# A change to a kernel

A Trainium2 kernel in Tile. Each change is traced through the code before it is run; then its result is given, and at the end why.

## The inputs

From the reference program:

~~~python
D_MODEL = 1024
BATCH = 1
SEQ = 512
DEPTH = 1
D_MIX = D_MODEL
HEAD_DIM = 64
RWKV_HEADS = 6
D_RWKV = RWKV_HEADS * HEAD_DIM
DECAY_LORA = 64
AAA_LORA = 64
GATE_LORA = 128
RWKV_LNX_EPS = 64e-5
MOBA_HEADS = 6
D_MOBA = MOBA_HEADS * HEAD_DIM
MOBA_BLOCK = 256
MOBA_TOPK = 3
MOBA_QCHUNK = 32
GMLP_GROUPS = 4
D_GMLP = GMLP_GROUPS * HEAD_DIM
GMLP_CHUNK = 128
D_FF = ((8 * D_MODEL // 3 + 255) // 256) * 256
NORM_EPS = 1e-6
A_COLS = 3 * D_RWKV + DECAY_LORA + AAA_LORA + GATE_LORA
B_COLS = 3 * D_MOBA
C_COLS = 2 * D_GMLP
D_IN = A_COLS + B_COLS + C_COLS
kernel_name = "hymba_rwkv7_moba_gmlp_block"
_first_inputs = setup_inputs
_narrow_inputs = setup_inputs
~~~

The reference program's inputs, by name, type and shape:

~~~text
x: float32 [1, 512, 1024]
pre_mix_g: float32 [1, 1024]
w_in: float32 [1, 1024, 3072]
rwkv_mu: float32 [1, 1408]
rwkv_w0: float32 [1, 384]
rwkv_w2: float32 [1, 64, 384]
rwkv_a0: float32 [1, 384]
rwkv_a2: float32 [1, 64, 384]
rwkv_g2: float32 [1, 128, 384]
rwkv_k_k: float32 [1, 384]
rwkv_k_a: float32 [1, 384]
rwkv_r_k: float32 [1, 6, 64]
rwkv_lnx_g: float32 [1, 384]
rwkv_lnx_b: float32 [1, 384]
gmlp_ln_g: float32 [1, 256]
gmlp_ln_b: float32 [1, 256]
gmlp_w_s: float32 [1, 4, 128, 128]
gmlp_b_s: float32 [1, 4, 128]
w_out: float32 [1, 1024, 1024]
post_mix_g: float32 [1, 1024]
pre_ffn_g: float32 [1, 1024]
w_ffn_in: float32 [1, 1024, 5632]
w_ffn_out: float32 [1, 2816, 1024]
post_ffn_g: float32 [1, 1024]
~~~

## The kernel

This version passes the check below. Parts that the changes do not touch are left out, as marked.

~~~python
import math
from contextlib import ExitStack
import concourse.bass as bass
import concourse.tile as tile
from concourse import mybir
from concourse._compat import with_exitstack
F32 = mybir.dt.float32
F32R = mybir.dt.float32r
BF = mybir.dt.bfloat16
AF = mybir.ActivationFunctionType
OP = mybir.AluOpType
AX = mybir.AxisListType
S = 512
D = 1024
KB = D // 128
NB = S // 128
HD = 64
DR = 384
NP = 3
CH = 64
NC = S // CH
FF = 2816
# ... lines 23 to 29 stand in the diff
NEG = -1.0e30
PRI_W = 20000
PRI_R = 4000
C1 = -0.5 * math.exp(-0.5)
GELU_C = math.sqrt(2.0 / math.pi)
class Order:
    def __init__(self, tc):
        self.tc, self.t, self.side, self.events = tc, 0.0, [], {}
    def spend(self, cols, dt):
        self.t += max(0.42 * cols, 107.0) if dt == F32R else 0.84 * cols if dt == F32 else 0.42 * cols
    def signal(self, name, after=0.0):
        self.events[name] = self.t + after
    def add(self, gen, rank, high=0):
        self.side.append([rank, len(self.side), 0.0, gen, high])
        self.side.sort(key=lambda s: s[:2])
# ... lines 45 to 47 left out
        with self.tc.high_priority(offset=s[4]):
# ... lines 49 to 53 left out
    def pump(self):
        while True:
            s = next((s for s in self.side if self.when(s) <= self.t), None)
            if s is None:
                return
            self.step(s)
    def until(self, name=None):
        self.pump()
        while self.side if name is None else name not in self.events:
            s = min(self.side, key=self.when)
            assert self.when(s) < math.inf, (name, [x[2] for x in self.side])
            self.t = max(self.t, self.when(s))
            self.pump()
        if name is not None:
            self.t = max(self.t, self.events[name])
            self.pump()
@with_exitstack
def block_kernel(ctx: ExitStack, tc: tile.TileContext, x, pre_mix_g, w_in, rwkv_mu, rwkv_w0, rwkv_w2,
# ... lines 72 to 76 left out
    od = Order(tc)
    class pe:
        @staticmethod
        def matmul(out_, lhsT, rhs, **kw):
            n = 1
            for e in rhs.shape[1:]:
                n *= e
            od.spend(n, rhs.dtype)
            return nc.tensor.matmul(out_, lhsT, rhs, **kw)
        @staticmethod
        def transpose(out_, in_, idn):
            od.spend(in_.shape[0], F32)
            return nc.tensor.transpose(out_, in_, idn)
    ctx.enter_context(tc.manual_schedule(engines={mybir.EngineType.PE}))
    const = ctx.enter_context(tc.tile_pool(name="const", bufs=1))
    wpool = ctx.enter_context(tc.tile_pool(name="wpool", bufs=2))
    ps = ctx.enter_context(tc.tile_pool(name="ps", bufs=1, space=bass.MemoryType.PSUM))
    def bank(name, bufs):
        return ps.tile([128, 512], F32, name=name, bufs=bufs)
# ... lines 96 to 106 stand in the diff
    out_rows = out[0].rearrange("(t p) d -> p t d", p=128)
    def ct(shape, name, dt=F32):
        return const.tile(shape, dt, name=name)
    def brow(ap, n, parts=128):
        return bass.AP(tensor=ap.tensor, offset=ap.offset, ap=[[0, parts], [1, n]])
    def w_load(src, ks, c0, nc_):
        n = (ks.stop - ks.start + (ks.step or 1) - 1) // (ks.step or 1) * nc_
        t = wpool.tile([128, 1024], F32, name="wf")[:, :n]
# ... lines 115 to 117 left out
    wspool = ctx.enter_context(tc.tile_pool(name="wsplit", bufs=2))
    class Feed:
        def __init__(self, specs, pools=(wspool,), on_pool=(), halve=False):
            self.specs, self.pools, self.on_pool, self.halve = specs, pools, on_pool, halve
            self.pos, self.ready = 0, []
        def load(self):
            i = self.pos
            self.pos += 1
            return i, w_load(*self.specs[i])
        def split(self, it):
            i, t = it
            sp_ = self.pools[i % len(self.pools)]
            h = sp_.tile([128, 1024], F32R, name="wh")[:, :t.shape[1]]
            l = sp_.tile([128, 1024], F32R, name="wl")[:, :t.shape[1]]
            n = t.shape[1]
            eng = pool if i in self.on_pool else dve
            cuts = [slice(0, n)] if not self.halve else [slice(0, n // 2), slice(n // 2, n)]
            for c in cuts:
                act.activation(h[:, c], t[:, c], AF.Copy)
            for c in cuts:
                eng.tensor_tensor(l[:, c], t[:, c], h[:, c].bitcast(F32), op=OP.subtract)
            self.ready.append((h, l))
        def next(self):
            with tc.high_priority(offset=PRI_W):
                if not self.ready:
                    self.split(self.load())
                return self.ready.pop(0)
    def fm_cols(c0):
        return (w_in[0], slice(0, 8), c0, 128)
# ... lines 147 to 159 stand in the diff
    ident = ct([128, 128], "ident")
    pool.memset(ident, 1.0)
    pool.affine_select(out=ident, in_=ident, pattern=[[1, 128]], compare_op=OP.is_equal, fill=0.0,
                       base=0, channel_multiplier=-1)
    mhalf = ct([128, 32], "mhalf")
    pool.memset(mhalf, -0.5)
    h1 = const.tile([128, KB, S], F32R, name="bigh")
    l1 = const.tile([128, KB, S], F32R, name="bigl")
# ... lines 168 to 182 stand in the diff
        rows_in(11, rwkv_w0[0], 3)
        rows_in(14, rwkv_a0[0], 3)
        rows_in(17, rwkv_k_k[0], 3)
        rows_in(20, rwkv_k_a[0], 3)
        rows_in(23, rwkv_r_k[0].rearrange("h d -> (h d)"), 3)
        rows_in(26, rwkv_lnx_g[0], 3)
        rows_in(29, rwkv_lnx_b[0], 3)
# ... lines 190 to 242 stand in the diff
        return keep.tile(shape, dt, name=name)
    half = kt([128, 6], "half")
    dve.tensor_scalar(half, cols[:, W0:W0 + 6], 0.5, None, op0=OP.mult)
    kah = kt([128, 3], "kah")
# ... lines 247 to 254 stand in the diff
    pool.memset(onesbd[64:128, 64:128], 1.0)
    cbd = kt([128, 128], "cbd")
    pool.tensor_scalar(cbd, onesbd, -1.0 / HD, 0.0, op0=OP.mult, op1=OP.add)
    pool.tensor_tensor(cbd, cbd, ident, op=OP.add)
    hsel = kt([128, 2], "hsel")
# ... lines 260 to 262 left out
    hselm = kt([128, 2], "hselm")
    pool.tensor_scalar(hselm, hsel, 1.0 / HD, 0.0, op0=OP.mult, op1=OP.add)
    cmask = kt([128, NC, CH], "cmask")
    pool.memset(cmask, 1.0)
    pool.memset(cmask[:, :, 0:1], 0.0)
    pmask = kt([128, 2, CH], "pmask")
    pool.memset(pmask, 1.0)
    for h in range(2):
        r = slice(64 * h, 64 * h + 64)
        pool.affine_select(out=pmask[r, 0, :], in_=pmask[r, 0, :], pattern=[[1, CH]], compare_op=OP.is_gt,
# ... lines 273 to 282 stand in the diff
                       channel_multiplier=1)
    identb = kt([128, 128], "identb", BF)
    dve.tensor_copy(identb, ident)
    lora = kt([128, DR], "lora")
    act.dma_start(lora[0:64, :], rwkv_w2[0])
    act.dma_start(lora[64:128, :], rwkv_a2[0])
    g2 = kt([128, DR], "g2")
    act.dma_start(g2, rwkv_g2[0])
    att = ph1.enter_context(tc.tile_pool(name="att", bufs=1))
    ar = keep.tile([128, NP, NC, 2, CH], F32, name="ar")
    bkt = keep.tile([128, NP * NC, 128], F32, name="bkt")
# ... lines 294 to 300 stand in the diff
    u2 = att.tile([128, 2, S], F32, name="u2")
    vt = att.tile([128, NB, DR], F32, name="vt")
# ... lines 303 to 316 stand in the diff
    VT = [kT[:, p, :] for p in range(NP)]
# ... lines 318 to 324 stand in the diff
    def dense_fm():
        wh, wl = feed.next()
        wh = wh.rearrange("p (k c) -> p k c", k=KB)
        wl = wl.rearrange("p (k c) -> p k c", k=KB)
        p = acc()
        for k in range(KB):
            pe.matmul(p, wh[:, k], h1[:, k], start=(k == 0), stop=False)
            pe.matmul(p, wh[:, k], l1[:, k], start=False, stop=False)
            pe.matmul(p, wl[:, k], h1[:, k], start=False, stop=(k == KB - 1))
            if k < KB - 1:
                od.pump()
        return p
    def dense_tm(units, n, per, banks):
        ps_ = [f() for f in banks]
        nk = KB // units
        for i in range(units):
            wh, wl = feed.next()
            wh = wh.rearrange("p (k c) -> p k c", k=nk)
            wl = wl.rearrange("p (k c) -> p k c", k=nk)
            for t in range(NB):
                tk = slice(128 * t, 128 * t + 128)
                p = ps_[t // per][:, n * (t % per):n * (t % per) + n]
                for kk in range(nk):
                    k = nk * i + kk
                    pe.matmul(p, h1[:, k, tk], wh[:, kk], start=(k == 0 and t % per == 0), stop=False,
                              skip_group_check=True)
                    pe.matmul(p, h1[:, k, tk], wl[:, kk], start=False, stop=False, skip_group_check=True)
                    pe.matmul(p, l1[:, k, tk], wh[:, kk], start=False, stop=(k == KB - 1), skip_group_check=True)
# ... lines 353 to 362 stand in the diff
        return pr.tile([128, S], F32, name=name, bufs=bufs)
    HR = [slice(0, 64), slice(64, 128)]
    ens, tas, k2s, rxs = {}, {}, {}, {}
    def decay(p):
        pc_ = slice(128 * p, 128 * p + 128)
        ep = eps_[p % 2]
        pz = sb()
        pe.matmul(pz, lora[0:64, pc_], wdad[0:64, :], start=True, stop=True)
        pa = sb()
        pe.matmul(pa, lora[64:128, pc_], wdad[64:128, :], start=True, stop=True)
        ld = pt2("ld", 1)
        act.activation(ld, pz, AF.Tanh, bias=half[:, p:p + 1], scale=0.5)
        tas[p] = ta = pt2("ta")
        act.activation(ta, pa, AF.Tanh, bias=half[:, 3 + p:4 + p], scale=0.5)
        dve.tensor_scalar(ld, ld, C1, C1, op0=OP.mult, op1=OP.add)
        lc = pt2("lc", 1)
        dve.tensor_tensor_scan(lc, cmask.rearrange("p c s -> p (c s)"), ld, 0.0, op0=OP.mult, op1=OP.add)
        act.activation(ep[:, :, 1:], v3(lc), AF.Exp)
        ens[p] = en = pt2("en")
        act.activation(en, lc, AF.Exp, scale=-1.0)
        pool.tensor_scalar(pcc[:, p, :], ep[:, :, CH], 1.0, 0.0, op0=OP.mult, op1=OP.add)
    def norms():
        yield "wdad"
        for p in range(NP):
            if p == 2:
                yield "pairs0"
# ... lines 389 to 397 stand in the diff
            rn = pr.tile([128, 8], F32, name="rn", bufs=2)
            dve.tensor_scalar(rn, pn[:, 0:8], 1e-24, None, op0=OP.max)
            pool.tensor_tensor(rn, rn, mhalf[:, 0:8], op=OP.pow)
            rxs[p] = rx = pt2("rx")
            act.copy(rx.rearrange("p (a i) -> p a i", a=8), rn.unsqueeze(2).to_broadcast([128, 8, 64]))
# ... lines 403 to 409 stand in the diff
            yield "norm%d" % p
            pr_ = ob()
            for t in range(NB):
                pe.transpose(pr_[:, 128 * t:128 * t + 128], rxs[p][:, 128 * t:128 * t + 128], ident)
            ta, ep, en, k2 = tas[p], eps_[p % 2], ens[p], k2s[p]
            kn = pt2("kn", 1)
            dve.scalar_tensor_tensor(kn, KT[p], cols[:, KK + p:KK + p + 1], pr_, op0=OP.mult, op1=OP.mult)
            dve.scalar_tensor_tensor(ar[:, p, :, 0, :], v3(kn), -1.0, ep[:, :, 0:CH], op0=OP.mult, op1=OP.mult)
            dve.scalar_tensor_tensor(kn, kn, 0.5, en, op0=OP.mult, op1=OP.mult)
            bk = pr.tile([128, NC, 2, CH], F32, name="bk", bufs=2)
            for h in range(2):
                q = HR[h]
                pool.tensor_tensor(bk[q, :, 1 - h, :], v3(k2[q]), v3(en[q]), op=OP.mult)
                dve.scalar_tensor_tensor(bk[q, :, h, :], v3(ta[q]), 1.0, v3(kn[q]), op0=OP.add, op1=OP.mult)
            yield 4000.0
            yield "r%d" % p
            r = RT[p]
# ... lines 427 to 433 stand in the diff
                                  ar[HR[h], p, 4 * cg + c].rearrange("p a s -> p (a s)"), start=True, stop=True)
                for h in range(2):
                    u = NC * p + 4 * cg
                    dve.tensor_tensor(p4[:, u:u + 4, h].rearrange("p c a s -> p c (a s)"),
                                      pp[h].rearrange("p (c a) -> p c a", c=4),
# ... lines 439 to 442 left out
            dve.scalar_tensor_tensor(RKT[p], r, cols[:, RK + p:RK + p + 1], k2, op0=OP.mult, op1=OP.mult)
            yield 2800.0
            for cg in range(2):
                pt = yb()
# ... lines 447 to 471 left out
    st_ = {}
    def inverse():
        yield "pairs2"
        prep.close()
        so = sol.enter_context(tc.tile_pool(name="sol", bufs=1))
        st_["tt"] = tt = so.tile([128, NP * NC, CH], F32, name="tt")
        st_["rn"] = so.tile([128, 24], F32, name="rn2")
        st_["y"] = so.tile([128, NP, S], F32, name="y")
# ... lines 480 to 483 left out
        st_["at2"] = sol.enter_context(tc.tile_pool(name="att2", bufs=1))
# ... lines 485 to 498 left out
        for k in range(1, 31):
# ... lines 500 to 503 left out
            dve.tensor_tensor(ta[:, k + 1:, :k], ta[:, k + 1:, :k], tv, op=OP.add)
# ... lines 505 to 508 left out
        for h in range(2):
            for b in range(2):
                q = slice(64 * h + 32 * b, 64 * h + 32 * b + 32)
                (act.copy if b else dve.tensor_copy)(tt[q, :, 32 * b:32 * b + 32], tc_[q, :NP * NC, :])
# ... lines 513 to 519 stand in the diff
                    pe.matmul(px[64 * h + 32:64 * h + 64, 32 * i:32 * i + 32], p4[64 * h:64 * h + 32, u, h, 0, 32:64],
                              tr[64 * h:64 * h + 32, u, :], start=True, stop=True)
            for h in range(2):
                q = slice(64 * h + 32, 64 * h + 64)
                (dve.tensor_copy if h else act.copy)(xo[q, 12 * hf:12 * hf + 12, :],
                                                     px[q, 0:384].rearrange("p (u s) -> p u s", s=32))
            yield 600.0
        p4v = p4.rearrange("p (a c) h g s -> p a c h g s", a=NP)
        for cs in (slice(0, 2), slice(2, NC)):
            for h in range(2):
                for p in range(NP):
                    e = (pool, act)[h] if cs.start == 0 else pool
                    if e is act:
                        act.copy(p4v[HR[h], p, cs, h, 0, :], ar[HR[h], p, cs, 0, :])
                    else:
                        pool.tensor_scalar(p4v[HR[h], p, cs, h, 0, :], ar[HR[h], p, cs, 0, :], 1.0, 0.0,
                                           op0=OP.mult, op1=OP.add)
        for h in range(2):
# ... lines 538 to 544 stand in the diff
                    q = slice(64 * h + 32, 64 * h + 64)
                    pe.matmul(px[64 * h:64 * h + 32, 32 * i:32 * i + 32], xo[q, u, :], tc_[q, u, :],
                              start=True, stop=True)
            for h in range(2):
                q = slice(64 * h, 64 * h + 32)
                (dve.tensor_copy if h else act.copy)(tt[q, 12 * hf:12 * hf + 12, 32:64],
                                                     px[q, 0:384].rearrange("p (u s) -> p u s", s=32))
            yield 600.0
    def chain():
        yield "values"
        tt, y = st_["tt"], st_["y"]
        for c in range(NC):
# ... lines 557 to 583 left out
            if c < NC - 1:
# ... lines 585 to 589 left out
                for h in range(2):
                    dve.tensor_tensor(sv[HR[h], :, c + 1, h, :], pX[HR[h], 0:192].rearrange("p (a b) -> p a b", a=NP),
                                      w[HR[h]], op=OP.add)
# ... lines 593 to 596 left out
                              start=False, stop=True, skip_group_check=True)
            act.copy(y[:, :, 64 * c:64 * c + 64], pY[:, 0:192].rearrange("p (a b) -> p a b", a=NP))
            if c % 4 == 3:
                od.signal("y%d" % (c // 4), 700.0)
            yield t0 + L_X - od.t
    def rwkv_out(th):
        yield "y%d" % th
        y, sq, rx = st_["y"], st_["sq"], st_["rx"]
        rn = st_["rn"][:, 12 * th:12 * th + 12]
# ... lines 606 to 612 stand in the diff
                          start=True, stop=True)
        dve.tensor_scalar(rn, pn[:, 0:12], 64e-5, None, op0=OP.add)
        pool.tensor_tensor(rn, rn, mhalf[:, 0:12], op=OP.pow)
        act.copy(rx.rearrange("p a (b i) -> p (a b) i", i=64), rn.unsqueeze(2).to_broadcast([128, 12, 64]))
# ... lines 617 to 623 stand in the diff
                pe.transpose(pt[:, 128 * t:128 * t + 128], rx[:, p, 128 * t:128 * t + 128], ident)
            pe.matmul(pg, g2[:, 128 * p:128 * p + 128], sg[:, tk], start=True, stop=True)
            z = y[:, p, tk]
            dve.scalar_tensor_tensor(z, z, cols[:, LG + p:LG + p + 1], pt, op0=OP.mult, op1=OP.mult)
            dve.scalar_tensor_tensor(z, z, cols[:, LB + p:LB + p + 1], bb[:, p, tk], op0=OP.add, op1=OP.add)
            dve.tensor_tensor(z, z, pg, op=OP.mult)
            yield 600.0
        yield "dense"
        for p in range(NP):
            z = y[:, p, tk]
            act.copy(mh[:, p, tk], z)
            dve.tensor_tensor(ml[:, p, tk], z, mh[:, p, tk].bitcast(F32), op=OP.subtract)
        od.signal("rwkv%d" % th)
    def rwkv():
        yield from products()
        yield from inverse()
        yield from chain()
    pos = {}
    def head(pair, hh):
        yield "qk%d" % pair
        yield "sol"
        yield "vt"
        if pair:
# ... lines 647 to 653 stand in the diff
            pe.matmul(s[:, n - 128:n], identb, negm, start=False, stop=True, skip_group_check=True)
            mx = att.tile([128, 4], F32, name="mx%d" % hh, bufs=2)
            dve.tensor_reduce(mx[:, 0:1], s[:, :n], axis=AX.X, op=OP.max)
            dve.tensor_scalar(mx[:, 1:2], mx[:, 0:1], -0.125, None, op0=OP.mult)
# ... lines 658 to 678 stand in the diff
        yield "head%d" % (2 * pair + 1)
        act.copy(qT[:, pair, :], pos[pair])
        od.signal("att%d" % pair)
        yield "dense"
        to_mix(3 + pair, qT[:, pair, :])
        od.signal("mix%d" % (3 + pair))
    def to_mix(kb, src):
        act.copy(mh[:, kb, :], src)
        dve.tensor_tensor(ml[:, kb, :], src, mh[:, kb, :].bitcast(F32), op=OP.subtract)
    zg = kT
    gt = att.tile([128, S], F32, name="gt", bufs=1)
    def gelu2(p, dst, t1):
        act.activation(t1, p, AF.Square)
        dve.tensor_scalar(t1, t1, 0.044715, 1.0, op0=OP.mult, op1=OP.add)
        dve.tensor_tensor(t1, t1, p, op=OP.mult)
        act.activation(t1, t1, AF.Tanh, scale=GELU_C)
        dve.scalar_tensor_tensor(dst, t1, 1.0, p, op0=OP.add, op1=OP.mult)
    def gmlp_norm():
        st = att.tile([128, 8], F32, name="st")
        for t in range(NB):
            act.activation(gt[:, 0:256], vg[:, t, :], AF.Copy, accum_out=st[:, t:t + 1])
            dve.tensor_scalar(st[:, t:t + 1], st[:, t:t + 1], 1.0 / 256, None, op0=OP.mult)
            dve.tensor_scalar(vg[:, t, :], vg[:, t, :], st[:, t:t + 1], None, op0=OP.subtract)
            act.activation(gt[:, 0:256], vg[:, t, :], AF.Square, scale=1.0 / 16, accum_out=st[:, 4 + t:5 + t])
        dve.tensor_scalar(st[:, 4:8], st[:, 4:8], 4e-6, None, op0=OP.add)
        pool.tensor_tensor(st[:, 4:8], st[:, 4:8], mhalf[:, 0:4], op=OP.pow)
        for t in range(NB):
            dve.scalar_tensor_tensor(vg[:, t, :], vg[:, t, :], st[:, 4 + t:5 + t], lng, op0=OP.mult, op1=OP.mult)
        dve.tensor_tensor(vg, vg, lnb.unsqueeze(1).to_broadcast([128, NB, 256]), op=OP.add)
    def gmlp():
# ... lines 709 to 715 stand in the diff
                    pe.matmul(pg[HR[h], 128 * t:128 * t + 128], vg[:, t, 64 * g:64 * g + 64], wst[:, g, :],
                              start=True, stop=True)
            dve.tensor_tensor(zg[:, gp, :].rearrange("p (t c) -> p t c", t=NB), pg.rearrange("p (t c) -> p t c", t=NB),
                              bsb[:, gp, :].unsqueeze(1).to_broadcast([128, NB, 128]), op=OP.add)
# ... lines 720 to 722 left out
            dve.scalar_tensor_tensor(u2[:, gp, :], u2[:, gp, :], 0.5, zg[:, gp, :], op0=OP.mult, op1=OP.mult)
        yield "dense"
        for gp in range(2):
# ... lines 726 to 739 stand in the diff
    od.add(values(), 2, PRI_R)
    for th in range(2):
        od.add(rwkv_out(th), 3, PRI_R)
    for b in range(3):
        for hh in range(2):
# ... lines 745 to 752 stand in the diff
                pe.transpose(pw[:, 128 * g:128 * g + 128], wsr[:, g, :], ident)
            dve.tensor_tensor(wst, pw.rearrange("p (g t) -> p g t", g=4),
                              tri.unsqueeze(1).to_broadcast([128, 4, 128]), op=OP.mult)
    od.until("pairs2")
    for t, p in enumerate(dense_tm(4, DR, 1, (acc, acc, sb, sb))):
        act.copy(vt[:, t, :], p[:, :DR])
    od.signal("vt", 1500.0)
    def dense_qk(b):
        for dst in (qT, kT):
            p = dense_fm()
            act.copy(dst[:, b, :], p)
            od.pump()
# ... lines 765 to 780 stand in the diff
        gelu2(p, u2[:, b, :], gt)
        od.signal("u%d" % b, 4000.0)
        od.pump()
    od.signal("dense")
    od.until()
    sol.close()
    ph1.close()
    ph2 = ExitStack()
    res = ph2.enter_context(tc.tile_pool(name="res", bufs=1))
    wsp2 = ph2.enter_context(tc.tile_pool(name="wsplit2", bufs=2))
    wpools = (wspool, wsp2)
    x2 = res.tile([128, NB, D], F32, name="x2")
    for t in range(NB):
        sp.dma_start(x2[:, t, :], x_rows[:, t, :])
    grow = res.tile([128, D], F32, name="grow")
    act.dma_start(grow, brow(post_mix_g[0], D))
    frow = res.tile([128, D], F32, name="frow")
    act.dma_start(frow, brow(pre_ffn_g[0], D))
    h2 = res.tile([128, KB, S], F32R, name="h2")
    l2 = res.tile([128, KB, S], F32R, name="l2")
    sm = res.tile([128, 8], F32, name="sm")
# ... lines 802 to 808 stand in the diff
            seq = []
            for ui in range(nun - tail):
                for t in range(NB):
                    seq.append((ui, t))
            for t in range(NB):
                for ui in range(nun - tail, nun):
                    seq.append((ui, t))
            for ui, t in seq:
                if ui not in ws:
                    wh, wl = specs.next()
                    ws[ui] = (wh.rearrange("p (k c) -> p k c", k=2), wl.rearrange("p (k c) -> p k c", k=2))
                wh, wl = ws[ui]
                tk = slice(128 * t, 128 * t + 128)
                for i in range(2):
                    k = units[ui][i]
                    first, last = ui == 0 and i == 0, ui == nun - 1 and i == 1
                    pe.matmul(pa[t], ah[k][:, tk], wh[:, i], start=first, stop=False)
                    pe.matmul(pa[t], ah[k][:, tk], wl[:, i], start=False, stop=False)
                    pe.matmul(pa[t], al[k][:, tk], wh[:, i], start=False, stop=last)
                    od.pump()
                if ui == nun - 1:
                    fin(hf, t, pa[t])
    def pair_slice(k):
        return slice(k[0], k[1] + 1, k[1] - k[0])
    o_units = [(3, 4), (0, 5), (1, 2), (6, 7)]
    ofeed = Feed([(w_out[0], pair_slice(k), 512 * hf, 512) for hf in range(2) for k in o_units], wpools)
# ... lines 835 to 842 stand in the diff
                return
            dve.scalar_tensor_tensor(rs[:, t:t + 1], sm[:, 2 * t:2 * t + 1], 1e-6, sm[:, 2 * t + 1:2 * t + 2],
                                     op0=OP.add, op1=OP.add)
            pool.tensor_tensor(rs[:, t:t + 1], rs[:, t:t + 1], mhalf[:, 0:1], op=OP.pow)
            for i, src in ((0, raw[:, t, :]), (1, y)):
                cs = slice(512 * i, 512 * i + 512)
                dve.scalar_tensor_tensor(x2[:, t, cs], src, rs[:, t:t + 1], x2[:, t, cs], op0=OP.mult, op1=OP.add)
                after(t, i)
        return fin
# ... lines 852 to 869 stand in the diff
            yield 0.0
        od.signal("h2_%d" % t, 1300.0)
    tm_gemm(ofeed, [mh[:, k] for k in range(KB)], [ml[:, k] for k in range(KB)], o_units, epilogue(grow, to_ffn), 4)
    FM = FB - KB
    fhm = res.tile([128, FM, S], F32R, name="fhm")
    flm = res.tile([128, FM, S], F32R, name="flm")
    fh = [fhm[:, i] if i < FM else mh[:, i - FM] for i in range(FB)]
    fl = [flm[:, i] if i < FM else ml[:, i - FM] for i in range(FB)]
    ffeed = Feed([(w_ffn_in[0], slice(0, 8), c + 128 * b, 128) for b in range(FB) for c in (0, FF)], wpools, on_pool=range(4))
    def gate(b, pg):
        f = res.tile([128, S], F32, name="etmp", bufs=2)
        act.activation(f, pg[0], AF.Silu)
        dve.tensor_tensor(f, f, pg[1], op=OP.mult)
        act.copy(fh[b], f)
        dve.tensor_tensor(fl[b], f, fh[b].bitcast(F32), op=OP.subtract)
    def ffn_mm(p, wh, wl, tk):
# ... lines 886 to 894 left out
    for th in range(2):
# ... lines 896 to 900 left out
    for b in range(2, FB):
        pg = []
# ... lines 903 to 939 left out
~~~

## The check

Each version is built for the chip and then run in the instruction-level simulator with its race detector on. The run must end, and the outputs must be finite and agree with the reference within bounds. A version can fail by a data race, a semaphore race, a deadlock, NaN or inf, wrong values, a read of memory that it has not written, or a refusal by the build. The simulator fills memory that was never written with NaN and refuses most reads of bytes that still belong to an earlier tile. Tile gives a tile its slot at its first write; tiles of one tag take their slots in the order in which the code first writes them, while other ready work may be reordered; a deadlock over slots is found when the kernel is built.

## Change 1, to the kernel above

~~~diff
--- before.py
+++ after.py
@@ -23,7 +23,8 @@
 FB = FF // 128
 A_COLS = 1408
 T_INV = 29000.0
-T_TURN = 9500.0
+T_TURN = 7500.0
+N_WARM = 24
 L_R, L_A, L_X = 1100.0, 1200.0, 1200.0
 Q0, K0, V0 = 1408, 1792, 2176
 U0, G0 = 2560, 2816
@@ -96,11 +97,11 @@
     def acc():
         return bank("acc", 2)
     def rb():
-        return bank("rb", 2)
+        return bank("rb", 1)
     def yb():
         return bank("yb", 1)
     def sb():
-        return bank("sb", 2)
+        return bank("sb", 3)
     def ob():
         return bank("ob", 1)
     x_rows = x[0].rearrange("(t p) d -> p t d", p=128)
@@ -147,13 +148,15 @@
     A_ORDER = [9, 3, 0, 4, 1, 5, 2, 6, 7, 8]
     specs = [fm_cols(128 * j) for j in A_ORDER]
     specs += [(w_in[0], slice(2 * i, 2 * i + 2), V0, DR) for i in range(4)]
-    specs += [fm_cols(Q0), fm_cols(K0), fm_cols(1280), fm_cols(Q0 + 128), fm_cols(K0 + 128),
-              (w_in[0], slice(0, 4), G0, 256), (w_in[0], slice(4, 8), G0, 256), fm_cols(Q0 + 256), fm_cols(K0 + 256),
+    specs += [fm_cols(Q0), fm_cols(K0), (w_in[0], slice(0, 4), G0, 256), (w_in[0], slice(4, 8), G0, 256),
+              fm_cols(Q0 + 128), fm_cols(K0 + 128), fm_cols(1280), fm_cols(Q0 + 256), fm_cols(K0 + 256),
               fm_cols(U0), fm_cols(U0 + 128)]
     feed = Feed(specs, on_pool=[1, 3, 5, 7, 9] + list(range(10, len(specs))), halve=True)
     NPR = 32
-    prow = ct([NPR, 128], "prow")
-    grow0 = ct([KB, 128], "grow0")
+    p0 = ExitStack()
+    p0p = p0.enter_context(tc.tile_pool(name="p0", bufs=1))
+    prow = p0p.tile([NPR, 128], F32, name="prow")
+    grow0 = p0p.tile([KB, 128], F32, name="grow0")
     act.dma_start(grow0, pre_mix_g[0].rearrange("(r c) -> r c", c=128))
     def rows_in(r0, ap, n):
         sp.dma_start(prow[r0:r0 + n, :], ap.rearrange("(r c) -> r c", c=128))
@@ -168,15 +171,26 @@
     ss = ct([128, 4], "ss")
     rs = ct([128, 4], "rs")
     cols = ct([128, NPR], "cols")
+    omu = ct([128, 11], "omu")
+    wdad = ct([128, S], "wdad")
+    MU, W0, A0, KK, KA, RK, LG, LB = 0, 11, 14, 17, 20, 23, 26, 29
+    def shift(p, j, dst):
+        act.activation(dst, p, AF.Copy, scale=omu[:, j:j + 1])
+        dve.scalar_tensor_tensor(dst[:, 1:], p[:, :S - 1], cols[:, MU + j:MU + j + 1], dst[:, 1:],
+                                 op0=OP.mult, op1=OP.add)
     gcol = ct([128, KB], "gcol")
-    p0 = ExitStack()
-    p0p = p0.enter_context(tc.tile_pool(name="p0", bufs=1))
     xt = p0p.tile([128, NB, D], F32, name="xt")
     junk = p0p.tile([128, D], BF, name="junk")
-    with tc.high_priority(offset=2 * PRI_W):
+    dgx = p0p.tile([128, NB, 128], F32, name="dgx")
+    ET = mybir.EngineType
+    with tc.manual_schedule(engines={ET.PE, ET.Activation, ET.DVE, ET.Pool, ET.SP}):
+        act.activation(ss[:, 0:4], mhalf[:, 0:4], AF.Square)
+        pc = yb()
+        for _ in range(N_WARM):
+            pe.transpose(pc[:, 0:128], ident, ident)
         for t in range(2):
             sp.dma_start(xt[:, t, :], x_rows[:, t, :])
-        first = [feed.load() for _ in range(2)]
+        first = [feed.load()[1] for _ in range(2)]
         for t in range(2, NB):
             sp.dma_start(xt[:, t, :], x_rows[:, t, :])
         rows_in(0, rwkv_mu[0], 11)
@@ -190,53 +204,68 @@
         pc = ob()[:, :KB]
         pe.transpose(pc, grow0, ident[:KB, :KB])
         dve.tensor_copy(gcol, pc)
-        def norm_x(th):
-            for t in range(2 * th, 2 * th + 2):
-                act.activation(junk, xt[:, t, :], AF.Square, scale=1.0 / 32, accum_out=ss[:, t:t + 1])
-                dve.tensor_scalar(rs[:, t:t + 1], ss[:, t:t + 1], 1e-6, None, op0=OP.add)
-                pool.tensor_tensor(rs[:, t:t + 1], rs[:, t:t + 1], mhalf[:, 0:1], op=OP.pow)
-                dve.tensor_scalar(xt[:, t, :], xt[:, t, :], rs[:, t:t + 1], None, op0=OP.mult)
-        def turn_x(th):
+        def norm_x(t):
+            act.activation(junk, xt[:, t, :], AF.Square, scale=1.0 / 32, accum_out=ss[:, t:t + 1])
+            pool.tensor_scalar(rs[:, t:t + 1], ss[:, t:t + 1], 1.0, 1e-6, op0=OP.mult, op1=OP.add)
+            pool.tensor_tensor(rs[:, t:t + 1], rs[:, t:t + 1], mhalf[:, 0:1], op=OP.pow)
+            dve.tensor_scalar(dgx[:, t, :], ident, rs[:, t:t + 1], None, op0=OP.mult)
+        def turn_x(th, k):
             tk = slice(256 * th, 256 * th + 256)
+            pt = sb()[:, :256]
+            for t in range(2):
+                pe.matmul(pt[:, t * 128:(t + 1) * 128], xt[:, 2 * th + t, k * 128:(k + 1) * 128], dgx[:, 2 * th + t, :],
+                          start=True, stop=True)
+            cp = act.activation(h1[:, k, tk], pt, AF.Copy, scale=gcol[:, k:k + 1])
+            dve.scalar_tensor_tensor(l1[:, k, tk], pt, gcol[:, k:k + 1], h1[:, k, tk].bitcast(F32),
+                                     op0=OP.mult, op1=OP.subtract)
+            return cp
+        two = [acc(), acc()]
+        wh = [wspool.tile([128, 1024], F32R, name="wh") for _ in range(2)]
+        wl = [wspool.tile([128, 1024], F32R, name="wl") for _ in range(2)]
+        def split(i, c, eng):
+            c = slice(512 * c, 512 * c + 512)
+            act.activation(wh[i][:, c], first[i][:, c], AF.Copy)
+            eng.tensor_tensor(wl[i][:, c], first[i][:, c], wh[i][:, c].bitcast(F32), op=OP.subtract)
+        def dense(i, th, w, a, k):
+            tk = slice(256 * th, 256 * th + 256)
+            ck = slice(128 * k, 128 * k + 128)
+            pe.matmul(two[i][:, tk], w[i][:, ck], a[:, k, tk], start=(k == 0 and w is wh and a is h1),
+                      stop=(k == KB - 1 and w is wl))
+        def block(i, th, turn=False):
             for k in range(KB):
-                pt = (rb if k % 2 else sb)()[:, :256]
-                for t in range(2):
-                    pe.transpose(pt[:, t * 128:(t + 1) * 128], xt[:, 2 * th + t, k * 128:(k + 1) * 128], ident)
-                act.activation(h1[:, k, tk], pt, AF.Copy, scale=gcol[:, k:k + 1])
-                dve.scalar_tensor_tensor(l1[:, k, tk], pt, gcol[:, k:k + 1], h1[:, k, tk].bitcast(F32),
-                                         op0=OP.mult, op1=OP.subtract)
-                yield 250.0
+                dense(i, th, wh, h1, k)
+                if turn and k < 4:
+                    cp = turn_x(th, k + 4)
+                dense(i, th, wh, l1, k)
+            for k in range(KB):
+                dense(i, th, wl, h1, k)
+            return cp if turn else None
         norm_x(0)
-        feed.split(first[0])
-        for _ in turn_x(0):
-            pass
-        feed.split(first[1])
         norm_x(1)
-    def second_half():
-        yield 3000.0
-        yield from turn_x(1)
+        split(0, 0, dve)
+        split(0, 1, pool)
+        for k in range(2):
+            turn_x(0, k)
+        for c in range(2):
+            split(1, c, pool)
+        for k in range(2, 4):
+            turn_x(0, k)
+        block(0, 0, True)
+        norm_x(2)
+        norm_x(3)
+        block(1, 0)
         pc = ob()[:, :32]
         pe.transpose(pc, prow, ident[:32, :32])
         dve.tensor_copy(cols, pc)
-        od.signal("x")
-    def dense_first(n):
-        wl_ = [tuple(w.rearrange("p (k c) -> p k c", k=KB) for w in feed.next()) for _ in range(n)]
-        out_ = [acc() for _ in range(n)]
-        for th in range(2):
-            tk = slice(256 * th, 256 * th + 256)
-            for (wh, wl), p in zip(wl_, out_):
-                for k in range(KB):
-                    pe.matmul(p[:, tk], wh[:, k], h1[:, k, tk], start=(k == 0), stop=False)
-                    pe.matmul(p[:, tk], wh[:, k], l1[:, k, tk], start=False, stop=False)
-                    pe.matmul(p[:, tk], wl[:, k], h1[:, k, tk], start=False, stop=(k == KB - 1))
-                    od.pump()
-            od.until("x")
-        return out_
-    od.t = 0.0
-    od.add(second_half(), 0, 2 * PRI_W)
-    two = dense_first(2)
+        dve.tensor_scalar(omu, cols[:, MU:MU + 11], -1.0, 1.0, op0=OP.mult, op1=OP.add)
+        for k in range(4):
+            turn_x(1, k)
+        past = block(0, 1, True)
+        shift(two[0], 9, wdad)
+        act.activation(wdad[0:64, :], wdad[0:64, :], AF.Tanh)
+        od.signal("wdad", 2300.0)
+        block(1, 1)
     p0.close()
-    MU, W0, A0, KK, KA, RK, LG, LB = 0, 11, 14, 17, 20, 23, 26, 29
     ph1 = ExitStack()
     keep = ph1.enter_context(tc.tile_pool(name="keep", bufs=1))
     def kt(shape, name, dt=F32):
@@ -247,8 +276,6 @@
     dve.tensor_scalar(kah, cols[:, KA:KA + 3], 0.5, None, op0=OP.mult)
     kao = kt([128, 3], "kao")
     dve.tensor_scalar(kao, cols[:, KA:KA + 3], -0.5, 1.0, op0=OP.mult, op1=OP.add)
-    omu = kt([128, 11], "omu")
-    dve.tensor_scalar(omu, cols[:, MU:MU + 11], -1.0, 1.0, op0=OP.mult, op1=OP.add)
     onesbd = kt([128, 128], "onesbd")
     pool.memset(onesbd, 0.0)
     pool.memset(onesbd[0:64, 0:64], 1.0)
@@ -273,10 +300,6 @@
                            fill=0.0, base=0, channel_multiplier=-1)
         pool.affine_select(out=pmask[r, 1, :], in_=pmask[r, 1, :], pattern=[[1, CH]], compare_op=OP.is_ge,
                            fill=0.0, base=0, channel_multiplier=-1)
-    tri = kt([128, 128], "tri")
-    pool.memset(tri, 1.0)
-    pool.affine_select(out=tri, in_=tri, pattern=[[1, 128]], compare_op=OP.is_ge, fill=0.0, base=0,
-                       channel_multiplier=-1)
     negm = kt([128, 128], "negm", BF)
     pool.memset(negm, 0.0)
     pool.affine_select(out=negm, in_=negm, pattern=[[-1, 128]], compare_op=OP.is_ge, fill=NEG, base=0,
@@ -294,7 +317,7 @@
     p4 = keep.tile([128, NP * NC, 2, 2, CH], F32, name="p4")
     sv = keep.tile([128, NP, NC, 2, CH], F32, name="sv")
     bb = keep.tile([128, NP, S], F32, name="bb")
-    sg = keep.tile([128, S], F32, name="sg")
+    sg = wdad
     pcc = keep.tile([128, NP, NC], F32, name="pcc")
     qT = att.tile([128, 3, S], F32, name="qT")
     kT = att.tile([128, 3, S], F32, name="kT")
@@ -303,14 +326,15 @@
     vg = att.tile([128, NB, 256], F32, name="vg")
     wst = att.tile([128, 4, 128], F32, name="wst")
     wsr = att.tile([128, 4, 128], F32, name="gt")
-    act.dma_start(wsr, gmlp_w_s[0].rearrange("g t s -> t g s"))
     bsb = att.tile([128, 2, 128], F32, name="bsb")
-    for g in range(4):
-        act.dma_start(bsb[64 * (g % 2):64 * (g % 2) + 64, g // 2, :], brow(gmlp_b_s[0, g], 128, 64))
     lng = att.tile([128, 256], F32, name="lng")
     lnb = att.tile([128, 256], F32, name="lnb")
-    act.dma_start(lng, brow(gmlp_ln_g[0], 256))
-    act.dma_start(lnb, brow(gmlp_ln_b[0], 256))
+    with tc.issue_after(past.ins):
+        act.dma_start(wsr, gmlp_w_s[0].rearrange("g t s -> t g s"))
+        for g in range(4):
+            act.dma_start(bsb[64 * (g % 2):64 * (g % 2) + 64, g // 2, :], brow(gmlp_b_s[0, g], 128, 64))
+        act.dma_start(lng, brow(gmlp_ln_g[0], 256))
+        act.dma_start(lnb, brow(gmlp_ln_b[0], 256))
     mh, ml = h1, l1
     RT = [qT[:, p, :] for p in range(NP)]
     KT = [vt.rearrange("p t c -> p (t c)")[:, S * p:S * p + S] for p in range(NP)]
@@ -318,7 +342,10 @@
     RKT = [u2[:, 0, :], u2[:, 1, :], vg[:, 0:2, :].rearrange("p t c -> p (t c)")]
     prep = ExitStack()
     pr = prep.enter_context(tc.tile_pool(name="prep", bufs=1))
-    wdad = pr.tile([128, S], F32, name="wdad")
+    tri = pr.tile([128, 128], F32, name="tri")
+    pool.memset(tri, 1.0)
+    pool.affine_select(out=tri, in_=tri, pattern=[[1, 128]], compare_op=OP.is_ge, fill=0.0, base=0,
+                       channel_multiplier=-1)
     eps_ = [pr.tile([128, NC, CH + 1], F32, name="ep%d" % i) for i in range(2)]
     for e in eps_:
         pool.memset(e[:, :, 0:1], 1.0)
@@ -353,10 +380,6 @@
                     if i < units - 1 or t < NB - 1 or kk < nk - 1:
                         od.pump()
         return ps_
-    def shift(p, j, dst):
-        act.activation(dst, p, AF.Copy, scale=omu[:, j:j + 1])
-        dve.scalar_tensor_tensor(dst[:, 1:], p[:, :S - 1], cols[:, MU + j:MU + j + 1], dst[:, 1:],
-                                 op0=OP.mult, op1=OP.add)
     def v3(t):
         return t.rearrange("p (c s) -> p c s", c=NC)
     def pt2(name, bufs=2):
@@ -389,9 +412,9 @@
             decay(p)
             yield "k%d" % p
             k = KT[p]
-            sq = pt2("sq")
+            sq = pt2("sq", 1)
             act.activation(sq, k, AF.Square, scale=cols[:, KK + p:KK + p + 1])
-            yield 900.0
+            yield 1500.0
             pn = ob()
             for t in range(NB):
                 pe.matmul(pn[:, 2 * t:2 * t + 2], sq[:, 128 * t:128 * t + 128], hsel, start=True, stop=True)
@@ -403,7 +426,7 @@
             k2s[p] = k2 = pt2("k2")
             dve.tensor_scalar(k2, tas[p], kah[:, p:p + 1], kao[:, p:p + 1], op0=OP.mult, op1=OP.add)
             dve.tensor_tensor(k2, k2, k, op=OP.mult)
-            od.signal("norm%d" % p, 3300.0)
+            od.signal("norm%d" % p, 4500.0)
             yield 0.0
     def products():
         for p in range(NP):
@@ -427,7 +450,7 @@
             dve.tensor_tensor(ar[:, p, :, 1, :], v3(r), ep[:, :, 1:], op=OP.mult)
             for cg in range(2):
                 yield 1200.0
-                pp = [rb(), rb()]
+                pp = [rb(), sb()]
                 for c in range(4):
                     for h in range(2):
                         pe.matmul(pp[h][:, 128 * c:128 * c + 128], bk[HR[h], 4 * cg + c].rearrange("p a s -> p (a s)"),
@@ -513,7 +536,7 @@
         yield T_INV
         xo = tmp[:, :768].rearrange("p (u s) -> p u s", s=32)
         for hf in range(2):
-            px = rb()
+            px = sb()
             for i in range(12):
                 u = 12 * hf + i
                 for h in range(2):
@@ -538,7 +561,7 @@
             pool.memset(sv[HR[h], :, 0, h, :], 0.0)
         yield 500.0
         for hf in range(2):
-            px = rb()
+            px = sb()
             for i in range(12):
                 u = 12 * hf + i
                 for h in range(2):
@@ -606,7 +629,7 @@
         tk = slice(256 * th, 256 * th + 256)
         act.activation(sq, y[:, :, tk], AF.Square)
         yield 1000.0
-        pn = rb()
+        pn = sb()
         for p in range(NP):
             for t in range(2):
                 pe.matmul(pn[:, 4 * p + 2 * t:4 * p + 2 * t + 2], sq[:, p, 128 * t:128 * t + 128], hselm,
@@ -617,7 +640,7 @@
         yield 4000.0
         yield "sg"
         for p in range(NP):
-            pt = rb()
+            pt = sb()
             pg = pt[:, 256:512]
             pt = pt[:, 0:256]
             for t in range(2):
@@ -647,7 +670,7 @@
             yield "att%d" % (pair - 1)
         a = 2 * pair + hh
         q = HR[hh]
-        for qb in range(NB):
+        def scores(qb):
             n = 128 * qb + 128
             s = sb()
             pe.matmul(s[:, :n], qT[q, pair, n - 128:n], kT[q, pair, :n], start=True, stop=False, skip_group_check=True)
@@ -658,21 +681,32 @@
             e = st_["at2"].tile([128, S], F32, name="ee%d" % hh, bufs=2)
             act.activation(e[:, :n], s[:, :n], AF.Exp, bias=mx[:, 1:2], scale=0.125, accum_out=mx[:, 2:3])
             dve.reciprocal(mx[:, 3:4], mx[:, 2:3])
-            dve.tensor_scalar(e[:, :n], e[:, :n], mx[:, 3:4], None, op0=OP.mult)
-            yield 1900.0 + 2.4 * n
+            dg = att.tile([128, 128], F32, name="dg%d" % hh)
+            dve.tensor_scalar(dg, ident, mx[:, 3:4], None, op0=OP.mult)
+            return e, dg
+        def turned(qb, e, dg):
+            n = 128 * qb + 128
             pt = sb()
             for kb in range(qb + 1):
-                pe.transpose(pt[:, 128 * kb:128 * kb + 128], e[:, 128 * kb:128 * kb + 128], ident)
+                pe.matmul(pt[:, 128 * kb:128 * kb + 128], e[:, 128 * kb:128 * kb + 128], dg, start=True, stop=True)
             pts = st_["at2"].tile([128, NB, 128], F32, name="pts%d" % hh)
             act.copy(pts[:, :qb + 1, :], pt[:, :n].rearrange("p (k c) -> p k c", c=128))
-            yield 700.0 + 0.8 * n
+            return pts
+        def weighted(qb, pts):
+            n = 128 * qb + 128
             if pair not in pos:
                 pos[pair] = ob()
-            po = pos[pair]
             for kb in range(qb + 1):
-                pe.matmul(po[q, n - 128:n], vt[:, kb, 64 * a:64 * a + 64], pts[:, kb, :],
+                pe.matmul(pos[pair][q, n - 128:n], vt[:, kb, 64 * a:64 * a + 64], pts[:, kb, :],
                           start=(qb == 0), stop=(kb == qb), skip_group_check=True)
-            yield 0.0
+        e = scores(0)
+        for qb in range(NB):
+            yield 1800.0 + 2.0 * (128 * qb + 128)
+            pts = turned(qb, *e)
+            if qb < NB - 1:
+                e = scores(qb + 1)
+            yield 700.0 + 0.8 * (128 * qb + 128)
+            weighted(qb, pts)
         od.signal("head%d" % a)
     def attention(pair):
         yield "head%d" % (2 * pair)
@@ -709,7 +743,7 @@
         yield "vg"
         yield "att1"
         for gp in range(2):
-            pg = rb()
+            pg = sb()
             for t in range(NB):
                 for h in range(2):
                     g = 2 * gp + h
@@ -726,14 +760,9 @@
             to_mix(6 + gp, u2[:, gp, :])
         od.signal("mix6")
     def block_a(p, j):
-        if j == 9:
-            shift(p, 9, wdad)
-            act.activation(wdad[0:64, :], wdad[0:64, :], AF.Tanh)
-            od.signal("wdad", 2300.0)
-        else:
-            pi, w = j % 3, j // 3
-            shift(p, j, (RT, KT, VT)[w][pi])
-            od.signal("rkv"[w] + str(pi), 1700.0)
+        pi, w = j % 3, j // 3
+        shift(p, j, (RT, KT, VT)[w][pi])
+        od.signal("rkv"[w] + str(pi), 2300.0 if w == 2 else 1700.0)
         od.pump()
     od.add(rwkv(), 0, PRI_R)
     od.add(norms(), 1, PRI_R)
@@ -745,8 +774,8 @@
             od.add(head(b, hh), 4)
         od.add(attention(b), 4)
     od.add(gmlp(), 5)
-    for i, j in enumerate(A_ORDER):
-        block_a(two.pop(0) if two else dense_fm(), j)
+    for i, j in enumerate(A_ORDER[1:]):
+        block_a(dense_fm() if i else two[1], j)
         if i == 4:
             pw = ob()
             for g in range(4):
@@ -765,16 +794,16 @@
         od.signal("qk%d" % b, 800.0)
     od.until("values")
     dense_qk(0)
+    for t, p in enumerate(dense_tm(2, 256, 2, (acc, acc))):
+        gelu2(p, vg[:, 2 * t:2 * t + 2, :].rearrange("p t c -> p (t c)"), gt)
+    gmlp_norm()
+    od.signal("vg", 25000.0)
+    dense_qk(1)
     p = dense_fm()
     shift(p, 10, sg)
     act.activation(sg, sg, AF.Tanh, scale=0.5)
     dve.tensor_scalar(sg, sg, 0.5, 0.5, op0=OP.mult, op1=OP.add)
     od.signal("sg", 2500.0)
-    dense_qk(1)
-    for t, p in enumerate(dense_tm(2, 256, 2, (acc, acc))):
-        gelu2(p, vg[:, 2 * t:2 * t + 2, :].rearrange("p t c -> p (t c)"), gt)
-    gmlp_norm()
-    od.signal("vg", 18000.0)
     dense_qk(2)
     for b in range(2):
         p = dense_fm()
@@ -802,7 +831,7 @@
     raw = res.tile([128, NB, 512], F32, name="raw")
     def tm_gemm(specs, ah, al, units, fin, by_token, flip=0):
         for hf in range(2):
-            pa = [f() for f in ((rb, rb, yb, ob) if hf ^ flip else (acc, acc, sb, sb))]
+            pa = [f() for f in ((rb, yb, ob, sb) if hf ^ flip else (acc, acc, sb, sb))]
             ws = {}
             nun = len(units)
             tail = by_token if hf else 0
@@ -835,8 +864,7 @@
     def epilogue(gr, after):
         def fin(hf, t, p):
             cs = slice(512 * hf, 512 * hf + 512)
-            junk = res.tile([128, 512], BF, name="junk2")
-            act.activation(junk, p, AF.Square, scale=1.0 / 32, accum_out=sm[:, 2 * t + hf:2 * t + hf + 1])
+            act.activation(res.tile([128,512],BF,name="jk"), p, AF.Square, scale=1.0 / 32, accum_out=sm[:, 2 * t + hf:2 * t + hf + 1])
             y = raw[:, t, :] if hf == 0 else res.tile([128, 512], F32, name="etmp", bufs=2)
             dve.tensor_tensor(y, p, gr[:, cs], op=OP.mult)
             if hf == 0:
@@ -852,18 +880,23 @@
     def to_ffn(t, hf):
         if hf:
             od.add(turn(t), t, PRI_R)
+            od.signal("fin%d" % t)
     def turn(t):
-        xs = res.tile([128, D], F32, name="xs", bufs=2)
         act.activation(raw[:, t, :].bitcast(BF), x2[:, t, :], AF.Square, scale=1.0 / 32, accum_out=ss[:, t:t + 1])
-        dve.tensor_scalar(ss[:, t:t + 1], ss[:, t:t + 1], 1e-6, None, op0=OP.add)
+        xs = res.tile([128, D], F32, name="xs", bufs=1)
+        dve.tensor_tensor(xs, x2[:, t, :], frow, op=OP.mult)
+        pool.tensor_scalar(ss[:, t:t + 1], ss[:, t:t + 1], 1.0, 1e-6, op0=OP.mult, op1=OP.add)
         pool.tensor_tensor(ss[:, t:t + 1], ss[:, t:t + 1], mhalf[:, 0:1], op=OP.pow)
-        dve.scalar_tensor_tensor(xs, x2[:, t, :], ss[:, t:t + 1], frow, op0=OP.mult, op1=OP.mult)
+        dg = wdad[:, 128 * (t % 2):128 * (t % 2) + 128]
+        dve.tensor_scalar(dg, ident, ss[:, t:t + 1], None, op0=OP.mult)
         tk = slice(128 * t, 128 * t + 128)
-        yield T_TURN
+        yield "fin%d" % min(t + 1, NB - 1)
+        yield T_TURN if t < NB - 1 else T_TURN - 5000.0
         for i in range(2):
-            pt = rb()
+            pt = (yb if i else rb)()
             for k in range(4):
-                pe.transpose(pt[:, 128 * k:128 * k + 128], xs[:, 512 * i + 128 * k:512 * i + 128 * k + 128], ident)
+                pe.matmul(pt[:, 128 * k:128 * k + 128], xs[:, 512 * i + 128 * k:512 * i + 128 * k + 128], dg,
+                          start=True, stop=True)
             p3 = pt.rearrange("p (k c) -> p k c", k=4)
             act.copy(h2[:, 4 * i:4 * i + 4, tk], p3)
             dve.tensor_tensor(l2[:, 4 * i:4 * i + 4, tk], p3, h2[:, 4 * i:4 * i + 4, tk].bitcast(F32), op=OP.subtract)
~~~

### Trace

1. Hunks in order.
   - `T_TURN` goes 9500 to 7500 and `N_WARM` is new. `rb` goes 2 to 1 banks and `sb` 2 to 3.
   - The specs are reordered. `prow` and `grow0` move to `p0p`; `omu` and `wdad` become const tiles, and `dgx` is new.
   - The prologue becomes a five-engine manual schedule with warm-up transposes, diagonal matmuls and hand-made `split`, `dense` and `block`.
   - `sg = wdad`; some DMAs sit under `issue_after(past.ins)`; `tri` moves to `prep`.
   - `sq` gets one buffer and some delays change. `pp` becomes `[rb(), sb()]`; `px`, `pn`, `pt` and `pg` move to `sb`.
   - Heads are pipelined with `dg`. `block_a` loses j = 9, and the gate and qk blocks are reordered.
   - `tm_gemm` takes other banks. `turn` gets a single `xs`, a `dg` inside `wdad`, and waits on "fin".

2. PSUM count: acc 2 + rb 1 + yb 1 + sb 3 + ob 1 = 8 banks of 2 KiB, as the core has.

3. Prologue data. `first` takes specs 0 and 1 (A_ORDER 9 and 3) and `pos` becomes 2. Later `feed.next()` finds `ready` empty and loads spec 2, which is j = 0. The loop over `A_ORDER[1:]` gives `two[1]` to j = 3 and then `dense_fm()` to j = 0, so weights and blocks agree.
   `split` covers columns 0..511 and 512..1023 of each weight. In `block(0, 0, True)`, trip k = 0 turns column block 4 and k = 3 turns 7; trip k = 4 reads h1 block 4, already turned. Blocks 0..3 are turned before the call. For th = 1 the same holds, with `norm_x(2)` and `norm_x(3)` earlier.

4. Does a second `start` in one bank spoil a sum? The Trainium skill says `first_mm` clears bits over the whole bank, not data. `dense` starts only at k = 0 with `wh` and `h1`, and half 0 of `two[0]` has had its last `wl` matmul before half 1 starts. The finished half is only read later, so its data stand. In `turn_x` each 128-column product is a single matmul, so clearing bits also does no harm.

5. The diagonal product: `xt[...]` as lhsT and `dgx` as rhs give out[m, n] = x[n, m]·rs[n], the scaled transpose. `gcol` is copied before the first `turn_x`; `cols` and `omu` are written before `shift(two[0], 9, wdad)`. That shift reads `two[0]` while `block(1, 1)` writes `two[1]`, the other acc bank. The new Pool operations have only SBUF operands.

6. `wdad` shared with `sg`: the decay matmuls read `wdad`, and `shift(p, 10, sg)` is traced after `od.until("values")`, past all three pairs. The last `sg` read, in `rwkv_out`, precedes the `od.until()` that drains the side work. These two uses are ordered in the code.

7. `tri` in `prep`: `prep.close()` follows "pairs2", which needs the r2 block, j = 2. In `A_ORDER[1:]` that is index 5, while `wst` is formed at index 4 (j = 5). The read precedes the close.

8. `sb` contention: `dense_tm(4, ...)` holds two sb banks after "pairs2", leaving one for `px`, whose readers are plain copies that wait for no later PE work. `decay` needs two, but runs before "pairs2". The chain lines that may use the single `rb` are left out, so they are not judged.

9. Heads: `dg%d` is a new tile in each `scores` call, so each matmul sees its own diagonal; `scores(qb + 1)` comes only after `turned(qb, *e)` has been traced. `pos` holds ob, which no other printed part wants by then.

10. Space: const gains wdad 2048 + omu 44 and loses prow and grow0 1024 bytes. `keep` loses sg, tri and omu; `att` gains 1024 for two `dg`; `res` loses 4096 from `xs`. No phase grows much.

11. `turn`: the first part writes `dg = wdad[:, 128 * (t % 2):...]`, two slots for four tokens blocks. The matmuls that read it come after `yield "fin%d" % min(t + 1, NB - 1)` and `yield T_TURN`. Question: is turn(0)'s read traced before turn(2)'s write to the same columns 0..127?
    In `o_units` with by_token 4, hf = 1 has tail = 4, so `seq` is token by token. Each t costs 4 units · 2 · 3 = 24 F32R matmuls of 512 columns, 24 · 0.42 · 512 = 5161 units of `od.t`. With fin0 at T0, fin1 is T0 + 5161 and fin2 is T0 + 10322.
    The next pump comes three matmuls later (645). Turn(0) sees fin1 at about T0 + 5806 and then yields 7500, so its matmuls are traced at about T0 + 13306. Turn(2) is added at fin2 with time zero, so its first part is traced at about T0 + 10967.

12. Thus the order in the code is: dg(0) into columns 0..127, dg(1) into 128..255, dg(2) into columns 0..127, and only then turn(0)'s matmuls with its `dg`. `when` and `step` are partly left out, but `yield t0 + L_X - od.t` shows that a yielded number is a delay. Even counted from fin1 itself, 5161 + 7500 = 12661 is above 10967. With the old 9500 from the first part, turn(0) came at T0 + 10145, before turn(2); the added "fin" wait lengthens the distance.

13. Is the misuse a race or a deadlock? `wdad` is one const tile, so Tile orders turn(0)'s matmul after dg(2)'s write as an ordinary read after write; nothing is unordered. xs(1), with one buffer, waits for turn(0)'s matmuls, which now wait for dg(2). dg(2) needs only `ss` of block 2, from `x2`, not xs(1) or xs(2). DVE is not under manual order here, so dg(2) can pass the blocked xs write. No cycle is closed.

14. Effect: h2 and l2 of tokens 0..127 are scaled by the inverse norms of tokens 256..383. Turn(1) fares likewise if turn(3) runs first: fin3 is at T0 + 15483, against T0 + 18467 for turn(1)'s matmuls, though the pump after it is in left-out lines. The values are finite and initialized. The norms of different tokens differ by some percent, and SiLU prevents a later norm from cancelling that fully; the h/l split suggests a check much tighter than that.

15. Banks in `turn`: rb and yb hold pa[0] and pa[1] of hf = 1; the "fin" wait puts turn(0) after fin1, so both are free. That closes.

16. Weighing: the overwritten diagonal is set by the trace-time clock and holds on every schedule. A slot deadlock around `xs` is the lesser possibility. The forecast is wrong, finite values.

Verdict before the run: it gives wrong values (chance of passing: 10 in 100).

### Result

The version deadlocked.

~~~text
DeadlockException: Deadlock detected!
Tile wf_3408 (needed by I-3409, InstDMACopy from kernel.py::116) is waiting for a slot of tag 'wf' (without tag= or offset=, a tile's tag is its name) of pool 'wpool' (bufs=2); all of that tag's slots are held by wf_3341, wf_3372.
Tile wh_3343 (needed by I-3345, InstActivation from kernel.py::137) is waiting for a slot of tag 'wh' (without tag= or offset=, a tile's tag is its name) of pool 'wsplit' (bufs=2); all of that tag's slots are held by wh_3064, wh_3076.
Tile wh_3374 (needed by I-3376, InstActivation from kernel.py::137) is waiting for a slot of tag 'wh' (without tag= or offset=, a tile's tag is its name) of pool 'wsplit2' (bufs=2); all of that tag's slots are held by wh_3070, wh_3082.
Tile xs_3091 (needed by I-3092, InstTensorTensor from kernel.py::887) is waiting for a slot of tag 'xs' (without tag= or offset=, a tile's tag is its name) of pool 'res' (bufs=1); all of that tag's slots are held by xs_3012.
If the tiles on a line above must be live at the same time, raise bufs= for their tag or give some of them another tag.
  line 969, in kernel: with _tile.TileContext(nc, schedule_with_timeline_sim=True) as tc:
~~~

## Trying a fix

`xs_3091` waits for `xs_3012`, the only slot of `xs`; the `wf` and `wh` lines are likely followers of the stalled PE. The numbering fits turn(2) and turn(3). Turn(2) waits for "fin3" and then 7500; turn(3) passes "fin3" in the same pump and waits only 7500 - 5000 = 2500. So turn(3)'s matmuls precede turn(2)'s in PE's manual order. They need xs(3), whose slot only turn(2)'s later matmuls free: a cycle, which step 13 missed. The line `yield T_TURN if t < NB - 1 else T_TURN - 5000.0` sets it off, with one `xs`. Turn(3) must follow turn(2): waiting for "h2_2" ensures that without a second 4096-byte `xs`. Step 12's overwritten `dg` is a separate fault; four slots fit `wdad`'s 512 columns.

~~~diff
--- before.py
+++ after.py
@@ -888,9 +888,9 @@
         pool.tensor_scalar(ss[:, t:t + 1], ss[:, t:t + 1], 1.0, 1e-6, op0=OP.mult, op1=OP.add)
         pool.tensor_tensor(ss[:, t:t + 1], ss[:, t:t + 1], mhalf[:, 0:1], op=OP.pow)
-        dg = wdad[:, 128 * (t % 2):128 * (t % 2) + 128]
+        dg = wdad[:, 128 * t:128 * t + 128]
         dve.tensor_scalar(dg, ident, ss[:, t:t + 1], None, op0=OP.mult)
         tk = slice(128 * t, 128 * t + 128)
         yield "fin%d" % min(t + 1, NB - 1)
-        yield T_TURN if t < NB - 1 else T_TURN - 5000.0
+        yield T_TURN if t < NB - 1 else "h2_%d" % (t - 1)
         for i in range(2):
             pt = (yb if i else rb)()
~~~

Turn(2) signals "h2_2" after tracing its matmuls, so PE frees xs(2) before it meets turn(3). Each diagonal now keeps its own 128 columns, 4 * 128 = 512 in all, and `sg` is dead by then; no space is added. The remaining risks are the left-out feed-forward lines, which likely wait for the h2 signals, and a wrong value or race that the build failure hid. Passing is more likely than not. Chance of passing: 77 in 100.

The patched version gave wrong values.

~~~text
output 0 (1, 512, 1024): relative error 1.160e-01 (under 2e-2 is asked for); farthest at (0, 0, 71): -23.09648895263672 for -10.607545852661133
~~~

### A second try, on top of the first

The first fault is gone: the build now ends. A second one, hidden until now, shows at token 0. Both `rwkv_out` generators share `st_["rx"]`. Half 0 writes `rx`, waits for "sg", and only then transposes it; half 1 writes it after "y1". Change 1 moved the `sg` block behind the gate and qk(1). After "values" come 48 + 96/2 + 48 + 24 = 168 matmuls' worth of 512 columns: 168 * 215 = 36100, so "sg" opens near 38600. If the chain's eight steps end before "sg" opens, half 1 replaces `rx` first and tokens 0..255 get the norms of 256..511. Half 1 has to start after half 0's last read. A signal there keeps the new block order and guards `sq` too; a second `rx` would need left-out lines.

~~~diff
--- before.py
+++ after.py
@@ -625,4 +625,6 @@
     def rwkv_out(th):
         yield "y%d" % th
+        if th:
+            yield "gated0"
         y, sq, rx = st_["y"], st_["sq"], st_["rx"]
         rn = st_["rn"][:, 12 * th:12 * th + 12]
@@ -652,4 +654,5 @@
             dve.tensor_tensor(z, z, pg, op=OP.mult)
             yield 600.0
+        od.signal("gated0" if th == 0 else "gated1")
         yield "dense"
         for p in range(NP):
~~~

Half 0 signals "gated0" after tracing its three pairs, before it waits for "dense". Half 1 can therefore write neither `sq` nor `rx` until the last read of half 0 is in the program, whatever the clock says. Half 0 needs only "y0" and "sg", so no cycle of events arises, and no space or bank is added. What remains is a further wrong value, or a changed order of the `sb` tiles; neither seems likely. Chance of passing: 86 in 100.

The patched version passed the check.

The run confirms both cures together for the check; the patched version was not run on a chip. No run tested the `dg` hunk alone. The chain's length was not counted, as most of its lines are left out. The making of `st_["rx"]` and most of `when` and `step` are left out as well. The count of 38600 omits the side matmuls, which only raise it. "Half 1 has to start after half 0's last read" is too strict: a wait before the copy into `rx` would serve. In the order of the code, half 1's norms now come after half 0's gating, and turn(3) loses its short delay.

## Why change 1 failed

The first try's cause stands. A tile's slot returns only after its last reader, and on a manually ordered engine no reader may stand behind work that needs that slot. The rule comes from the slot message and from PE's manual schedule. Before the change there were two `xs` buffers, and one delay for every token kept the four turns in token order on PE.

The second fault has another rule. For one tile that two generators share, Tile orders conflicting accesses as the code traces them. A write traced too early is ordered properly and still destroys the value, so no race is reported. Before the change the `sg` block followed qk(0) directly: 72 matmuls of 512 columns put "sg" near 15483 + 2500 = 17983 after "values", side matmuls not counted. That version passed, so half 0 read its norms before half 1 replaced them. Nothing but this timing protected them.

On a chip. The build stops while the instructions are being ordered, so no program exists and nothing reaches a chip.

The trace in hindsight. Step 13 went wrong: "No cycle is closed." It tested xs(1) against dg(2), but never xs(3) against xs(2). Steps 11 and 14 timed the matmuls of turn(0) and turn(1) alone, for which 7500 is right; no step applied the printed `else T_TURN - 5000.0` to turn(3).

Step 14's fin3 is slightly low. Turn(0)'s eight F32 matmuls add 8 · 0.84 · 128 = 860, giving T0 + 16343.

Step 6 ordered the two uses of `wdad` rightly, but did not ask who waits for "sg" and what that generator holds meanwhile. Comparing both instances of `rwkv_out` could have pointed to the lost norms.

The overwritten diagonal of steps 11 to 14 follows from the printed delays, yet no run shows its values: the build stopped first, and the patched version gives each token its own columns. Step 16 ranked it above the deadlock although the build comes first. Wrong values did follow once the build ended, but with the diagonal already mended.

To carry over. When a change cuts a tag's buffers or gives instances of one generator different delays, list the order in which a manually ordered engine meets each instance's reads. Each tile's last read must come before any work on that engine that needs the tile that takes its slot. When a change moves the event that a generator waits for, check that no other code writes, during the wait, a tile that the generator still has to read.
